# A change to a kernel

A Trainium2 kernel in Tile for eight cores. Each change is traced through the code before it is run; then its result is given, and at the end why.

## The inputs

From the reference program:

~~~python
D_MODEL = 1024
BATCH = 1
SEQ = 512
DEPTH = 1
D_MIX = D_MODEL
CONV_CH = D_MIX // 2
CONV_K = 31
SB_HEADS = 8
SB_HEAD_DIM = (D_MIX - CONV_CH) // SB_HEADS
SB_WIDTH = SB_HEADS * SB_HEAD_DIM
BLOCK_Q = 128
MEM_LEN = 256
MEM_HEADS = 4
MEM_HEAD_DIM = D_MODEL // MEM_HEADS
D_FF = ((8 * D_MODEL // 3 + 127) // 128) * 128
FFN_K = 3
IN_WIDTH = 2 * CONV_CH + 3 * SB_WIDTH
DEEPNORM_ALPHA = (2.0 * DEPTH) ** 0.25
DEEPNORM_BETA = (8.0 * DEPTH) ** -0.25
LN_EPS = 1e-5
kernel_name = "hybrid_conformer_stickbreak_deepnorm_trunk"
_drawn_inputs = setup_float32
def setup_float32(seed: int = 0) -> dict:
    key = jax.random.key(0)
    ks = jax.random.split(key, 32)
    nrm = lambda k, shape, s: jax.random.normal(k, shape, jnp.float32) * s
    gain = lambda k, n: 1.0 + 0.05 * jax.random.normal(k, (DEPTH, n), jnp.float32)
    bias = lambda k, n: 0.01 * jax.random.normal(k, (DEPTH, n), jnp.float32)
    col = jnp.arange(IN_WIDTH)
    v_scale = jnp.where(col >= 2 * CONV_CH + 2 * SB_WIDTH, DEEPNORM_BETA, 1.0).astype(jnp.float32)
    w_in = nrm(ks[2], (DEPTH, D_MODEL, IN_WIDTH), D_MODEL ** -0.5) * v_scale
    return {
        "x": nrm(ks[0], (BATCH, SEQ, D_MODEL), 1.0),
        "mem": nrm(ks[1], (BATCH, MEM_LEN, D_MODEL), 1.0),
        "w_in": w_in,
        "conv_w": nrm(ks[3], (DEPTH, CONV_K, CONV_CH), CONV_K ** -0.5),
        "conv_b": bias(ks[4], CONV_CH),
        "conv_ln_g": gain(ks[5], CONV_CH),
        "conv_ln_b": bias(ks[6], CONV_CH),
        "w_out": nrm(ks[7], (DEPTH, D_MIX, D_MODEL), D_MIX ** -0.5 * DEEPNORM_BETA),
        "ln1_g": gain(ks[8], D_MODEL),
        "ln1_b": bias(ks[9], D_MODEL),
        "mem_wq": nrm(ks[10], (DEPTH, D_MODEL, D_MODEL), D_MODEL ** -0.5),
        "mem_wk": nrm(ks[11], (DEPTH, D_MODEL, D_MODEL), D_MODEL ** -0.5),
        "mem_wv": nrm(ks[12], (DEPTH, D_MODEL, D_MODEL), D_MODEL ** -0.5 * DEEPNORM_BETA),
        "mem_wo": nrm(ks[13], (DEPTH, D_MODEL, D_MODEL), D_MODEL ** -0.5 * DEEPNORM_BETA),
        "ln2_g": gain(ks[14], D_MODEL),
        "ln2_b": bias(ks[15], D_MODEL),
        "ffn_up": nrm(ks[16], (DEPTH, D_MODEL, 2 * D_FF), D_MODEL ** -0.5),
        "ffn_conv_w": nrm(ks[17], (DEPTH, FFN_K, 2 * D_FF), FFN_K ** -0.5),
        "ffn_conv_b": bias(ks[18], 2 * D_FF),
        "ffn_down": nrm(ks[19], (DEPTH, D_FF, D_MODEL), D_FF ** -0.5 * DEEPNORM_BETA),
        "ln3_g": gain(ks[20], D_MODEL),
        "ln3_b": bias(ks[21], D_MODEL),
    }
def setup_float32(seed=0):
    import zlib
    import numpy as np
    out = dict(_drawn_inputs(seed))
    spreads = {}
    factors = {'conv_b': 8.0,
     'conv_ln_g': 4.317,
     'conv_ln_b': 31.294,
     'ln1_b': 5.465,
     'ln2_b': 5.506,
     'ffn_conv_b': 8.0,
     'ln3_b': 5.509}
    for name, (base, spread) in spreads.items():
        noise = np.random.default_rng([zlib.crc32(name.encode()), seed]).standard_normal(out[name].shape)
        drawn = base * np.exp(spread * noise) if base else spread * noise
        out[name] = __import__('jax').numpy.asarray(drawn.astype(out[name].dtype))
    for name, factor in factors.items():
        out[name] = (out[name] * factor).astype(out[name].dtype)
    return out
def setup_inputs():
    return {k: jnp.asarray(v).astype(jnp.bfloat16) for k, v in setup_float32(0).items()}
~~~

## The kernel

This version passes the check below.

~~~python
from concourse import mybir
import concourse.bass as bass
BF = mybir.dt.bfloat16
F32 = mybir.dt.float32
ACT = mybir.ActivationFunctionType
OP = mybir.AluOpType
AX = mybir.AxisListType
G8 = [list(range(8))]
ALL = ("core_a", "core_b", "hbm")
QUAD = ("core_a", "core_b")
ALPHA = 2.0 ** 0.25
EPS = 1e-5
LNEXP = "natural_log_exp_and_others"
TANH = "exp_and_others"
SILU = "silu_and_others"
def input_shard_spec():
    return {
        "mem": (None, "hbm", None),
        "mem_wk": (None, None, QUAD),
        "mem_wv": (None, None, QUAD),
        "conv_w": (None, None, ALL),
        "conv_b": (None, ALL),
        "ffn_down": (None, ALL, None),
    }
def kernel(tc, ins, outs):
    nc = tc.nc
    pid = nc.partition_id()
    out = outs[0]
    with (
        nc.allow_low_precision("bf16 activations"),
        nc.allow_non_contiguous_dma("sliced weights"),
        tc.sbuf_pool(name="sb", bufs=1) as sb,
        tc.psum_pool(name="ps", bufs=8) as ps,
    ):
        def bank(name):
            return ps.tile([128, 512], F32, name=name, tag="bank")
        def bankb(name):
            return ps.tile([128, 1024], BF, name=name, tag="bank")
        onesb = sb.tile([128, 128], BF, name="onesb")
        nc.vector.memset(onesb[:], 1.0)
        ident = sb.tile([128, 128], BF, name="ident")
        nc.gpsimd.affine_select(out=ident[:], in_=onesb[:], pattern=[[-1, 128]], compare_op=OP.is_equal,
                                fill=0.0, base=0, channel_multiplier=1)
        zer = sb.tile([128, 512], BF, name="zer")
        nc.vector.memset(zer[:], 0.0)
        def transpose(o, i, n):
            nc.tensor.transpose(o, i, ident[0:n, 0:n])
        def warm(n, src, name):
            p = bank(f"pw_{name}")
            for _ in range(n):
                nc.tensor.matmul(p[:], zer[:, 0:128], src, start=True, stop=True)
        x = sb.tile([128, 4, 1024], BF, name="x", tag="x")
        xin = ins["x"][0].rearrange("(t p) f -> p t f", p=128)
        win = sb.tile([128, 8, 5, 64], BF, name="win")
        wsrc = ins["w_in"][0].rearrange("(k p) (j c) -> p k j c", p=128, j=5)
        def ldw(eng, j):
            eng.dma_start(out=win[:, :, j], in_=wsrc[:, :, j, bass.ds(pid * 64, 64)])
        cw = sb.tile([16, 2, 64], BF, name="cw")
        nc.vector.memset(cw[:], 0.0)
        cwin = ins["conv_w"][0]
        cr = sb.tile([9, 2, 64], BF, name="cr")
        for t in range(2):
            nc.sync.dma_start(out=x[:, t], in_=xin[:, t])
        ldw(nc.scalar, 1)
        ldw(nc.scalar, 0)
        nc.scalar.dma_start(out=cw[0:15], in_=cwin[0:30].rearrange("(k two) c -> k two c", two=2))
        nc.scalar.dma_start(out=cw[15:16, 0], in_=cwin[30:31])
        nc.scalar.preload_act_table_set(TANH)
        for t in range(2, 4):
            nc.sync.dma_start(out=x[:, t], in_=xin[:, t])
        ldw(nc.sync, 2)
        ldw(nc.sync, 3)
        ldw(nc.sync, 4)
        nc.gpsimd.dma_start(out=cr[8:9], in_=ins["conv_b"][:, :].unsqueeze(1).broadcast_to([1, 2, 64]))
        nc.gpsimd.dma_start(out=cr[0:4], in_=ins["conv_ln_g"][0].rearrange("(h r c) -> r h c", h=2, c=64))
        nc.gpsimd.dma_start(out=cr[4:8], in_=ins["conv_ln_b"][0].rearrange("(h r c) -> r h c", h=2, c=64))
        vr = sb.tile([32, 128], BF, name="vr")
        for i, n in enumerate(["ln1_g", "ln1_b", "ln2_g", "ln2_b"]):
            nc.gpsimd.dma_start(out=vr[8 * i:8 * i + 8], in_=ins[n][0].rearrange("(r c) -> r c", c=128))
        fr = sb.tile([8, 352], BF, name="fr")
        for j in range(2):
            nc.gpsimd.dma_start(out=fr[3 * j:3 * j + 3],
                                in_=ins["ffn_conv_w"][0].rearrange("r (j c) -> j r c", j=2)[j, :, bass.ds(pid * 352, 352)])
        nc.gpsimd.dma_start(out=fr[6:8],
                            in_=ins["ffn_conv_b"][0].rearrange("(j c) -> j c", j=2)[:, bass.ds(pid * 352, 352)])
        chain = []
        def load(o, i, depth=2):
            d = nc.sync.dma_start(out=o, in_=i)
            if len(chain) >= depth:
                tc.add_manual_dep(d.ins, chain[-depth].ins.name,
                                  mybir.DependencyInfo(mybir.DependencyClass.Sync, mybir.DependencyReason.DATA),
                                  reason="keep the DMA queues short")
            chain.append(d)
            return d
        memn = sb.tile([128, 1024], BF, name="memn")
        wk = sb.tile([128, 8, 256], BF, name="wk", tag="wk")
        wv = sb.tile([128, 8, 256], BF, name="wv", tag="wv")
        wout = sb.tile([128, 8, 1024], BF, name="wout", tag="wout")
        wq = sb.tile([128, 8, 1024], BF, name="wq")
        wo = sb.tile([128, 8, 1024], BF, name="wo")
        load(memn[:], ins["mem"][0])
        load(wk[:], ins["mem_wk"][0].rearrange("(k p) d -> p k d", p=128))
        load(wv[:], ins["mem_wv"][0].rearrange("(k p) d -> p k d", p=128))
        wosrc = ins["w_out"][0].rearrange("(h s p) f -> h p s f", h=2, p=64)
        for q in range(2):
            for h in range(2):
                load(wout[64 * h:64 * h + 64, 4 * q:4 * q + 4], wosrc[h][:, 4 * q:4 * q + 4])
        for t, n in ((wq, "mem_wq"), (wo, "mem_wo")):
            for q in range(4):
                wl = load(t[:, 2 * q:2 * q + 2], ins[n][0].rearrange("(k p) d -> p k d", p=128)[:, 2 * q:2 * q + 2])
        wup = sb.tile([128, 8, 2, 352], BF, name="wup")
        wdn = sb.tile([128, 3, 1024], BF, name="wdn")
        usrc = ins["ffn_up"][0].rearrange("(k p) (j c) -> p k j c", p=128, j=2)
        for q in range(2):
            for j in range(2):
                load(wup[:, 4 * q:4 * q + 4, j], usrc[:, 4 * q:4 * q + 4, j, bass.ds(pid * 352, 352)])
        load(wdn[:, 0:2], ins["ffn_down"][0, 0:256].rearrange("(k p) f -> p k f", p=128))
        load(wdn[0:96, 2], ins["ffn_down"][0, 256:352])
        ln3 = sb.tile([64, 2, 1024], BF, name="ln3")
        for i, n in enumerate(["ln3_g", "ln3_b"]):
            load(ln3[:, i], ins[n][0].unsqueeze(0).broadcast_to([64, 1024]))
        ident2 = sb.tile([128, 128], BF, name="ident2")
        for a in range(2):
            for b in range(2):
                nc.vector.tensor_copy(out=ident2[64 * a:64 * a + 64, 64 * b:64 * b + 64],
                                      in_=ident[64 * a:64 * a + 64, 64 * a:64 * a + 64])
        nones = sb.tile([128, 128], BF, name="nones")
        nc.vector.memset(nones[:], -1.0)
        tri = sb.tile([128, 128], BF, name="tri")
        nc.gpsimd.affine_select(out=tri[:], in_=nones[:], pattern=[[-1, 128]], compare_op=OP.is_ge,
                                fill=0.0, base=0, channel_multiplier=1)
        mask = sb.tile([128, 128], BF, name="mask")
        nc.gpsimd.affine_select(out=mask[:], in_=zer[:, 0:128], pattern=[[1, 128]], compare_op=OP.is_gt,
                                fill=-1e30, base=0, channel_multiplier=-1)
        ones1k = sb.tile([128, 128], BF, name="ones1k")
        nc.vector.memset(ones1k[:], 1.0 / 1024)
        ones512 = sb.tile([128, 128], BF, name="ones512")
        nc.vector.memset(ones512[:], 1.0 / 512)
        onef = sb.tile([1, 1], F32, name="onef")
        nc.vector.memset(onef[:], 1.0)
        epsb = sb.tile([128, 1], F32, name="epsb")
        nc.vector.memset(epsb[:], EPS)
        nhalf = sb.tile([64, 1], F32, name="nhalf")
        nc.vector.memset(nhalf[:], -0.5)
        ahi = sb.tile([128, 128], BF, name="ahi")
        nc.vector.tensor_scalar(out=ahi[:], in0=ident[:], scalar1=ALPHA, scalar2=None, op0=OP.mult)
        alo = sb.tile([128, 128], BF, name="alo")
        nc.vector.scalar_tensor_tensor(out=alo[:], in0=ident[:], scalar=ALPHA, in1=ahi[:], op0=OP.mult, op1=OP.subtract)
        U = sb.tile([128, 544], BF, name="U")
        nc.vector.memset(U[:, 0:30], 0.0)
        nc.vector.memset(U[64:128, 541:544], 0.0)
        warm(5, zer[:], "w0")
        xT = sb.tile([128, 8, 512], BF, name="xT")
        for t in range(4):
            for hf in range(2):
                pt = bankb(f"pxt{t}{hf}")
                for kk in range(4):
                    k = 4 * hf + kk
                    transpose(pt[:, kk * 128:(kk + 1) * 128], x[:, t, k * 128:(k + 1) * 128], 128)
                src = pt[:, 0:512].rearrange("p (k c) -> p k c", k=4)
                dst = xT[:, 4 * hf:4 * hf + 4, t * 128:(t + 1) * 128]
                if hf == 0:
                    nc.vector.tensor_copy(out=dst, in_=src)
                else:
                    nc.scalar.copy(dst, src)
            if t < 2:
                warm(2, x[:, t, 0:512], f"x{t}")
        pv = bankb("pvec")
        transpose(pv[:, 0:16], cw[:].rearrange("k a c -> k (a c)"), 16)
        wtap = sb.tile([128, 16], F32, name="wtap")
        nc.vector.tensor_scalar(out=wtap[:], in0=pv[:, 0:16], scalar1=0.5, scalar2=None, op0=OP.mult)
        dg = sb.tile([128, 16, 128], BF, name="dg", tag="dg")
        for q in range(2):
            nc.gpsimd.tensor_tensor(
                out=dg[:, 8 * q:8 * q + 8], in0=ident2[:].unsqueeze(1).broadcast_to([128, 8, 128]),
                in1=wtap[:, 8 * q:8 * q + 8].unsqueeze(2).broadcast_to([128, 8, 128]), op=OP.mult)
        pgl = bank("pgl")
        pqk = bank("pqk")
        for hf in range(2):
            c = slice(hf * 256, hf * 256 + 256)
            for k in range(8):
                nc.tensor.matmul(pgl[:, c], win[:, k, 0:2].rearrange("p j c -> p (j c)"), xT[:, k, c],
                                 start=k == 0, stop=k == 7)
        for hf in range(2):
            c = slice(hf * 256, hf * 256 + 256)
            for k in range(8):
                nc.tensor.matmul(pqk[:, c], win[:, k, 2:4].rearrange("p j c -> p (j c)"), xT[:, k, c],
                                 start=k == 0, stop=k == 7)
        transpose(pv[:, 16:25], cr[:].rearrange("r h c -> r (h c)"), 9)
        cvec = sb.tile([128, 9], F32, name="cvec")
        nc.vector.tensor_copy(out=cvec[:], in_=pv[:, 16:25])
        pv2 = bankb("pvec2")
        transpose(pv2[:, 0:32], vr[:], 32)
        for i in range(3):
            n = 128 if i < 2 else 96
            transpose(pv2[0:n, 32 + 8 * i:40 + 8 * i], fr[:, i * 128:i * 128 + n], 8)
        vec = sb.tile([128, 32], F32, name="vec")
        nc.vector.tensor_copy(out=vec[:], in_=pv2[:, 0:32])
        fvec = sb.tile([128, 3, 8], F32, name="fvec")
        nc.vector.tensor_copy(out=fvec[:, 0:2], in_=pv2[:, 32:48].rearrange("p (i r) -> p i r", i=2))
        nc.vector.tensor_copy(out=fvec[0:96, 2], in_=pv2[0:96, 48:56])
        vb = sb.tile([128, 32], BF, name="vb")
        nc.vector.tensor_copy(out=vb[:], in_=pv2[:, 0:32])
        gcol = []
        for i in range(2):
            gc = sb.tile([128, 8, 33], BF, name=f"gcol{i}")
            nc.gpsimd.memset(gc[:], 0.0)
            nc.gpsimd.tensor_copy(out=gc[:, :, 0], in_=vb[:, 16 * i:16 * i + 8])
            nc.gpsimd.tensor_copy(out=gc[:, :, 32], in_=vb[:, 16 * i + 8:16 * i + 16])
            gcol.append(gc)
        xo = sb.tile([128, 8, 64], BF, name="xo")
        nc.vector.tensor_copy(out=xo[:], in_=xT[:, :, bass.ds(pid * 64, 64)])
        th = sb.tile([64, 512], F32, name="th")
        ti = nc.scalar.activation(th[:], pgl[64:128], ACT.Tanh, scale=0.5)
        with tc.issue_after(ti.ins):
            nc.scalar.preload_act_table_set(LNEXP)
        nc.vector.scalar_tensor_tensor(out=U[0:64, 30:542], in0=th[:], scalar=1.0, in1=pgl[0:64], op0=OP.add, op1=OP.mult)
        nc.vector.tensor_copy(out=U[64:128, 29:541], in_=U[0:64, 30:542])
        qT = sb.tile([64, 512], BF, name="qT")
        kT = sb.tile([64, 512], BF, name="kT")
        nc.scalar.mul(qT[:], pqk[0:64], 0.125)
        nc.vector.tensor_copy(out=kT[:], in_=pqk[64:128])
        pcv = bank("pcv")
        def conv(k0, k1):
            for k in range(k0, k1):
                nc.tensor.matmul(pcv[:], dg[:, k], U[:, 2 * k:2 * k + 512], start=k == 0, stop=k == 15)
        conv(0, 8)
        sps = {}
        zs = {}
        t1s = {}
        def softplus_tail(jb):
            t1 = t1s[jb]
            w = 512 - 128 * jb
            nc.scalar.activation(t1[:], t1[:], ACT.Ln, bias=1.0)
            sp = sb.tile([128, w], BF, name=f"sp{jb}")
            nc.vector.tensor_tensor(out=sp[:], in0=zs[jb][:, 0:w], in1=t1[:], op=OP.max)
            sps[jb] = sp
        for jb in (3, 2, 1, 0):
            w = 512 - 128 * jb
            z = bank(f"z{jb}")
            zs[jb] = z
            nc.tensor.matmul(z[:, 0:w], kT[:, jb * 128:(jb + 1) * 128], qT[:, jb * 128:512], start=True, stop=False)
            nc.tensor.matmul(z[:, 0:128], ident[:], mask[:], start=False, stop=True)
            t1 = sb.tile([128, w], F32, name=f"t1_{jb}")
            nc.vector.tensor_scalar(out=t1[:], in0=z[:, 0:w], scalar1=40.0, scalar2=None, op0=OP.min)
            nc.scalar.activation(t1[:], t1[:], ACT.Exp)
            t1s[jb] = t1
            if jb:
                softplus_tail(jb)
        def xchg(stream, *sends):
            with tc.collective(replica_groups=G8, shared_outs=[s[0] for s in sends], sems=len(sends),
                               stream=stream) as cc:
                incs = [cc.remote_dma_broadcast_einops(d, s, remote_sem=cc.sems[i], **pat)
                        for i, (d, s, pat) in enumerate(sends)]
                for i, (d, s, pat) in enumerate(sends):
                    cc.wait_inc(cc.sems[i], incs[i], acquire=[d])
        A2A = dict(rearrange="R p S t -> S p R t")
        conv(8, 16)
        ms = tc.manual_schedule(engines={mybir.EngineType.PE, mybir.EngineType.DVE, mybir.EngineType.Activation})
        ms.__enter__()
        pvv = bank("pvv")
        for t in range(4):
            for k in range(8):
                nc.tensor.matmul(pvv[:, t * 64:t * 64 + 64], xT[:, k, t * 128:(t + 1) * 128], win[:, k, 4],
                                 start=k == 0, stop=k == 7)
        ust = sb.tile([128, 8, 64], BF, name="ust")
        usi = nc.scalar.activation(ust[:].rearrange("p a b -> p (a b)"), pcv[:], ACT.Identity, bias=cvec[:, 8:9])
        softplus_tail(0)
        v = sb.tile([128, 4, 64], BF, name="v")
        nc.vector.tensor_copy(out=v[:], in_=pvv[:, 0:256].rearrange("p (t c) -> p t c", t=4))
        comb = sb.tile([128, 8, 64], BF, name="comb")
        urecv = sb.tile([128, 8, 64], BF, name="urecv")
        xchg("u", (urecv[:], ust[:], A2A))
        aT = {}
        pav = bank("pav")
        def accumulate(jb):
            w = 512 - 128 * jb
            z = zs[jb]
            for j2 in range(3, jb, -1):
                nc.tensor.matmul(z[:, (j2 - jb) * 128:w], nones[:], sps[j2][:], start=False, stop=False,
                                 skip_group_check=True)
            nc.tensor.matmul(z[:, 0:w], tri[:], sps[jb][:], start=False, stop=True, skip_group_check=True)
        def weigh(jb):
            w = 512 - 128 * jb
            a = sb.tile([128, w], BF, name=f"a{jb}")
            nc.scalar.activation(a[:], zs[jb][:, 0:w], ACT.Exp)
            aT[jb] = a
        def gather(jb):
            nc.tensor.matmul(pav[0:64, jb * 128:512], v[:, jb], aT[jb][:], start=jb == 3, stop=jb == 0,
                             skip_group_check=True)
        for jb in (3, 2, 1):
            accumulate(jb)
            weigh(jb)
        memT = sb.tile([128, 8, 128], BF, name="memT")
        pm = bankb("pm")
        for k in range(8):
            transpose(pm[:, k * 128:(k + 1) * 128], memn[:, k * 128:(k + 1) * 128], 128)
        gather(3)
        gather(2)
        accumulate(0)
        weigh(0)
        gather(1)
        nc.vector.tensor_copy(out=memT[:], in_=pm[:].rearrange("p (k c) -> p k c", k=8))
        gather(0)
        ast = sb.tile([128, 8, 64], BF, name="ast")
        def stat_mm(st, h, hq, ones, nk):
            for i, t in enumerate((h, hq)):
                for k in range(nk):
                    nc.tensor.matmul(st[:, 64 * i:64 * i + 64], ones, t[:, k], start=k == 0, stop=k == nk - 1)
        def moments(st, name):
            var = sb.tile([128, 64], F32, name=f"var_{name}")
            nc.scalar.activation(var[:], st[:, 0:64], ACT.Square)
            mean = sb.tile([128, 64], F32, name=f"mean_{name}")
            nc.vector.tensor_copy(out=mean[:], in_=st[:, 0:64])
            nc.vector.tensor_tensor(out=var[:], in0=st[:, 64:128], in1=var[:], op=OP.subtract)
            nc.vector.tensor_scalar(out=var[:], in0=var[:], scalar1=0.0, scalar2=None, op0=OP.max)
            lnv = sb.tile([128, 64], F32, name=f"lnv_{name}")
            rstd = sb.tile([128, 64], F32, name=f"rstd_{name}")
            nc.scalar.activation(lnv[:], var[:], ACT.Ln, bias=epsb[:])
            nc.scalar.activation(rstd[:], lnv[:], ACT.Exp, scale=-0.5)
            return mean, lnv, rstd
        def normalize(eng, o, h, mean, rstd, nk, g, b, name):
            def wide(a):
                return a[:].unsqueeze(1).broadcast_to([128, nk, 64])
            t = sb.tile([128, nk, 64], F32, name=f"nrm_{name}", tag="nrm", bufs=1)
            eng.tensor_tensor(out=t[:], in0=h, in1=wide(mean), op=OP.subtract)
            eng.tensor_tensor(out=t[:], in0=t[:], in1=wide(rstd), op=OP.mult)
            eng.tensor_tensor(out=t[:], in0=t[:], in1=g.unsqueeze(2).broadcast_to([128, nk, 64]), op=OP.mult)
            eng.tensor_tensor(out=o, in0=t[:], in1=b.unsqueeze(2).broadcast_to([128, nk, 64]), op=OP.add)
        uh = sb.tile([128, 4, 64], BF, name="uh")
        uq = sb.tile([128, 4, 64], BF, name="uq")
        nc.vector.tensor_copy(out=ast[64:128].rearrange("p a b -> p (a b)"), in_=pav[0:64])
        nc.vector.tensor_copy(out=uh[0:64], in_=urecv[0:64, 0:4])
        nc.vector.tensor_copy(out=uh[64:128], in_=urecv[64:128, 4:8])
        xchg("a", (comb[64:128], ast[64:128], A2A))
        nc.scalar.activation(uq[:], uh[:], ACT.Square)
        KT = sb.tile([128, 2, 128], BF, name="KT")
        pk = bank("pk")
        stc = bank("pst_cv")
        def keys(d):
            for k in range(8):
                nc.tensor.matmul(pk[:, d * 128:(d + 1) * 128], wk[:, k, d * 128:(d + 1) * 128], memT[:, k],
                                 start=k == 0, stop=k == 7)
        keys(0)
        stat_mm(stc, uh, uq, ones512[:], 4)
        keys(1)
        mean, _, rstd = moments(stc, "cv")
        VC = sb.tile([128, 256], BF, name="VC")
        pvm = bank("pvm")
        for k in range(8):
            nc.tensor.matmul(pvm[:, 0:256], memT[:, k], wv[:, k], start=k == 0, stop=k == 7)
        un = sb.tile([128, 4, 64], F32, name="un")
        normalize(nc.vector, un[:], uh[:], mean, rstd, 4, cvec[:, 0:4], cvec[:, 4:8], "cv")
        ue = sb.tile([128, 4, 64], F32, name="ue")
        nc.vector.tensor_scalar(out=ue[:], in0=un[:], scalar1=-1.0, scalar2=40.0, op0=OP.mult, op1=OP.min)
        nc.scalar.activation(ue[:], ue[:], ACT.Exp)
        nc.scalar.activation(ue[:], ue[:], ACT.Ln, bias=1.0)
        nc.scalar.activation(ue[:], ue[:], ACT.Exp, scale=-1.0)
        nc.vector.tensor_scalar(out=KT[:], in0=pk[:, 0:256].rearrange("p (d c) -> p d c", d=2), scalar1=1.0 / 16,
                                scalar2=None, op0=OP.mult)
        nc.vector.tensor_copy(out=VC[:], in_=pvm[:, 0:256])
        KTall = sb.tile([128, 8, 2, 128], BF, name="KTall")
        Vall = sb.tile([128, 8, 256], BF, name="Vall")
        xchg("K", (KTall[:], KT[:], dict(repeat="R p d m -> S p R d m")), (Vall[:], VC[:], dict(repeat="R p d -> S p R d")))
        for h in range(2):
            p = slice(64 * h, 64 * h + 64)
            nc.vector.tensor_tensor(out=comb[0:64, 4 * h:4 * h + 4], in0=un[p], in1=ue[p], op=OP.mult)
        def pair(name):
            return [bank(f"{name}{h}") for h in range(2)]
        def alpha_residual(ps2, t):
            for h in range(2):
                f = t[:, 4 * h:4 * h + 4].rearrange("p k t -> p (k t)")
                nc.tensor.matmul(ps2[h][:, 0:256], ahi[:], f, start=True, stop=False, skip_group_check=True)
                nc.tensor.matmul(ps2[h][:, 0:256], alo[:], f, start=False, stop=False, skip_group_check=True)
        def project(ps2, w, t, m0, first):
            for m in range(m0, m0 + 4):
                for c in range(8):
                    nc.tensor.matmul(ps2[m // 4][:, (m % 4) * 64:(m % 4) * 64 + 64], w[:, c, m * 128:(m + 1) * 128], t[:, c],
                                     start=first and m % 4 == 0 and c == 0, stop=m % 4 == 3 and c == 7,
                                     skip_group_check=True)
        pbq = bank("pbq")
        def bias_query(k0, k1):
            for k in range(k0, k1):
                for d in range(8):
                    nc.tensor.matmul(pbq[:, d * 33:d * 33 + 33], wq[:, k, d * 128:(d + 1) * 128], gcol[0][:, k],
                                     start=k == 0 and d == 0, stop=k == 7, skip_group_check=True)
        py = pair("py")
        alpha_residual(py, xo)
        bias_query(0, 4)
        project(py, wout, comb, 0, False)
        project(py, wout, comb, 4, False)
        def evacuate(ps2, gi, name):
            hg = sb.tile([128, 8, 64], BF, name=f"hg{name}")
            h = sb.tile([128, 8, 64], BF, name=f"h{name}")
            hq = sb.tile([128, 8, 64], BF, name=f"hq{name}")
            for q in range(2):
                c = slice(4 * q, 4 * q + 4)
                src = ps2[q][:, 0:256].rearrange("p (m t) -> p m t", m=4)
                nc.vector.tensor_tensor(out=hg[:, c], in0=src,
                                        in1=vec[:, gi + 4 * q:gi + 4 * q + 4].unsqueeze(2).broadcast_to([128, 4, 64]),
                                        op=OP.mult)
                nc.scalar.copy(h[:, c], src)
                nc.scalar.activation(hq[:, c], src, ACT.Square)
            return hg, h, hq
        hg1, h1, hq1 = evacuate(py, 0, "1")
        P = sb.tile([64, 4, 256], BF, name="P")
        mx = sb.tile([64, 4], F32, name="mx")
        nb = sb.tile([64, 4], F32, name="nb")
        sm = sb.tile([64, 4], F32, name="sm")
        bias_query(4, 8)
        bq = sb.tile([128, 8, 33], BF, name="bq")
        nc.vector.tensor_copy(out=bq[:], in_=pbq[:, 0:264].rearrange("p (d c) -> p d c", d=8))
        pq = pair("pq")
        project(pq, wq, hg1, 0, True)
        st1 = bank("pst_ln1")
        stat_mm(st1, h1, hq1, ones1k[:], 8)
        project(pq, wq, hg1, 4, True)
        qm = sb.tile([128, 8, 64], BF, name="qm")
        def query_out(q):
            nc.vector.tensor_copy(out=qm[:, 4 * q:4 * q + 4], in_=pq[q][:, 0:256].rearrange("p (d t) -> p d t", d=4))
        query_out(0)
        mean1, lnv1, rstd1 = moments(st1, "ln1")
        query_out(1)
        aug1 = sb.tile([64, 64], BF, name="aug1")
        nc.gpsimd.memset(aug1[:], 0.0)
        nc.vector.tensor_scalar(out=aug1[0:1], in0=mean1[0:1], scalar1=-1.0, scalar2=None, op0=OP.mult)
        nc.scalar.activation(aug1[32:33], lnv1[32:33], ACT.Exp, scale=0.5)
        GB = sb.tile([64, 8, 128], BF, name="GB")
        pgb = pair("pgb")
        for q in range(2):
            for h in range(2):
                for d in range(2):
                    c = 4 * q + 2 * h
                    nc.tensor.matmul(pgb[q][0:33, 256 * h:256 * h + 256], bq[:, c + d], KTall[:, c:c + 2, d],
                                     start=d == 0, stop=d == 1)
            nc.scalar.copy(GB[0:33, 4 * q:4 * q + 4], pgb[q][0:33].rearrange("p (r m) -> p r m", r=4))
        psc = pair("ps")
        def scores(q):
            for h in range(2):
                for d in range(2):
                    c = 4 * q + 2 * h
                    nc.tensor.matmul(psc[q][0:64, 256 * h:256 * h + 256], qm[:, c + d], KTall[:, c:c + 2, d],
                                     start=h == 0 and d == 0, stop=False, skip_group_check=True)
        scores(0)
        nc.tensor.matmul(st1[0:64, 128:129], rstd1[0:1], onef[:], start=True, stop=True)
        nc.tensor.matmul(psc[0][0:64], aug1[0:33], GB[0:33, 0:4], start=False, stop=True, skip_group_check=True)
        scores(1)
        nc.tensor.matmul(psc[1][0:64], aug1[0:33], GB[0:33, 4:8], start=False, stop=True, skip_group_check=True)
        rt = sb.tile([64, 2], F32, name="rt")
        nc.vector.tensor_copy(out=rt[:, 0:1], in_=st1[0:64, 128:129])
        nc.vector.tensor_scalar(out=rt[:, 1:2], in0=st1[0:64, 128:129], scalar1=-1.0, scalar2=None, op0=OP.mult)
        for q in range(2):
            nc.vector.tensor_reduce(out=mx[:, 2 * q:2 * q + 2], in_=psc[q][0:64].rearrange("p (h m) -> p h m", h=2),
                                    axis=AX.X, op=OP.max)
            nc.vector.tensor_scalar(out=nb[:, 2 * q:2 * q + 2], in0=mx[:, 2 * q:2 * q + 2], scalar1=rt[:, 1:2],
                                    scalar2=None, op0=OP.mult)
            for h in range(2):
                c = 2 * q + h
                nc.scalar.activation(P[:, c], psc[q][0:64, h * 256:(h + 1) * 256], ACT.Exp, scale=rt[:, 0:1],
                                     bias=nb[:, c:c + 1], accum_out=sm[:, c:c + 1])
        x1 = sb.tile([128, 8, 64], BF, name="x1")
        normalize(nc.gpsimd, x1[:], h1[:], mean1, rstd1, 8, vec[:, 0:8], vec[:, 8:16], "ln1")
        po = pair("po")
        warm(6, qm[:].rearrange("p k t -> p (k t)"), "sm")
        rs = sb.tile([64, 4], F32, name="rs")
        dgs = sb.tile([64, 4, 64], BF, name="dgs")
        PT = sb.tile([128, 8, 64], BF, name="PT")
        oT = sb.tile([128, 8, 64], BF, name="oT")
        pp = [bankb(f"pp{h}") for h in range(2)]
        prs = pair("prs")
        for q in range(2):
            for h in (2 * q, 2 * q + 1):
                for m in range(2):
                    c = 2 * (h % 2) + m
                    nc.tensor.transpose(pp[q][:, c * 64:(c + 1) * 64], P[:, h, m * 128:m * 128 + 128], ident[0:64, 0:64])
            nc.vector.tensor_copy(out=PT[:, 4 * q:4 * q + 4],
                                  in_=pp[q][:, 0:256].rearrange("p (c t) -> p c t", c=4))
            nc.vector.reciprocal(out=rs[:, 2 * q:2 * q + 2], in_=sm[:, 2 * q:2 * q + 2])
            for h in (2 * q, 2 * q + 1):
                nc.vector.tensor_scalar(out=dgs[:, h], in0=ident[0:64, 0:64], scalar1=rs[:, h:h + 1], scalar2=None,
                                        op0=OP.mult)
            nc.tensor.matmul(prs[q][:, 0:128], onesb[0:64], dgs[:, 2 * q:2 * q + 2], start=True, stop=True)
            for h in (2 * q, 2 * q + 1):
                for d in range(2):
                    c = 2 * (h % 2) + d
                    for m in range(2):
                        nc.tensor.matmul(prs[q][:, 128 + c * 64:192 + c * 64], Vall[:, 2 * h + m, d * 128:d * 128 + 128],
                                         PT[:, 2 * h + m], start=m == 0, stop=m == 1)
            rsb = sb.tile([128, 2, 64], F32, name=f"rsb{q}")
            nc.scalar.copy(rsb[:], prs[q][:, 0:128].rearrange("p (h t) -> p h t", h=2))
            nc.vector.tensor_tensor(out=oT[:, 4 * q:4 * q + 4].rearrange("p (h d) t -> p h d t", h=2),
                                    in0=prs[q][:, 128:384].rearrange("p (h d t) -> p h d t", h=2, d=2),
                                    in1=rsb[:].unsqueeze(2).broadcast_to([128, 2, 2, 64]), op=OP.mult)
        alpha_residual(po, x1)
        project(po, wo, oT, 0, False)
        project(po, wo, oT, 4, False)
        hg2, h2, hq2 = evacuate(po, 16, "2")
        X2 = [sb.tile([128, 8, 4, 64], BF, name=f"X2{h}", tag=("dg", "wqT")[h]) for h in range(2)]
        xchg("x2", *[(X2[h][:], hg2[:, 4 * h:4 * h + 4], dict(repeat="R p k t -> S p R k t")) for h in range(2)])
        st2 = bank("pst_ln2")
        stat_mm(st2, h2, hq2, ones1k[:], 8)
        mean2, lnv2, rstd2 = moments(st2, "ln2")
        aug2 = sb.tile([64, 64], BF, name="aug2")
        nc.gpsimd.memset(aug2[:], 0.0)
        nc.vector.tensor_scalar(out=aug2[0:1], in0=mean2[0:1], scalar1=-1.0, scalar2=None, op0=OP.mult)
        li = nc.scalar.activation(aug2[32:33], lnv2[32:33], ACT.Exp, scale=0.5)
        nc.scalar.preload_act_table_set(SILU)
        rall = sb.tile([128, 8, 64], F32, name="rall")
        augall = sb.tile([64, 8, 64], BF, name="augall")
        xchg("st", (rall[:], rstd2[:], dict(repeat="R p t -> S p R t")),
             (augall[:], aug2[:], dict(repeat="R p t -> S p R t")))
        x2 = sb.tile([128, 8, 64], BF, name="x2")
        normalize(nc.gpsimd, x2[:], h2[:], mean2, rstd2, 8, vec[:, 16:24], vec[:, 24:32], "ln2")
        GBW = sb.tile([64, 6, 128], BF, name="GBW")
        def fold_up():
            p = bank("pgw")
            for j in range(2):
                for i in range(3):
                    n = 128 if i < 2 else 96
                    c = (j * 3 + i) * 33
                    for k in range(8):
                        nc.tensor.matmul(p[0:n, c:c + 33], wup[:, k, j, i * 128:i * 128 + n], gcol[1][:, k],
                                         start=k == 0, stop=k == 7)
            gw = sb.tile([128, 6, 33], BF, name="gw")
            for j in range(2):
                nc.vector.tensor_copy(out=gw[:, 3 * j:3 * j + 2], in_=p[:, 99 * j:99 * j + 66].rearrange("p (i c) -> p i c", i=2))
                nc.vector.tensor_copy(out=gw[0:96, 3 * j + 2], in_=p[0:96, 99 * j + 66:99 * j + 99])
            return gw
        def fold_rows(gw):
            p2 = bankb("pgw2")
            for j in range(2):
                for i in range(3):
                    n = 128 if i < 2 else 96
                    transpose(p2[0:33, (j * 3 + i) * 128:(j * 3 + i) * 128 + n], gw[0:n, j * 3 + i], n)
            for j in range(2):
                c = 384 * j
                nc.scalar.copy(GBW[0:33, 3 * j:3 * j + 2], p2[0:33, c:c + 256].rearrange("p (i c) -> p i c", i=2))
                nc.scalar.copy(GBW[0:33, 3 * j + 2, 0:96], p2[0:33, c + 256:c + 352])
        act = sb.tile([128, 3, 512], BF, name="act")
        def up(i, j, p, n, half):
            for kk in range(4):
                k = half * 4 + kk
                nc.tensor.matmul(p[0:n], wup[:, k, j, i * 128:i * 128 + n], X2[half][:, :, kk], start=k == 0, stop=False)
            if half == 1:
                nc.tensor.matmul(p[0:n], GBW[0:33, j * 3 + i, 0:n], augall[0:33], start=False, stop=True)
        gw = fold_up()
        order = [(0, 1), (0, 0), (1, 1), (1, 0), (2, 1), (2, 0)]
        pus = {}
        for i, j in order[0:3]:
            pus[i, j] = bank(f"pu{i}{j}")
            up(i, j, pus[i, j], 128 if i < 2 else 96, 0)
        fold_rows(gw)
        ys = {}
        for q, (i, j) in enumerate(order):
            n = 128 if i < 2 else 96
            if q >= 3:
                pus[i, j] = bank(f"pu{i}{j}")
                up(i, j, pus[i, j], n, 0)
            p = pus[i, j]
            up(i, j, p, n, 1)
            def sc(r):
                c = j * 3 + r if r < 3 else 6 + j
                return fvec[0:n, i, c:c + 1]
            u = sb.tile([128, 514], BF, name=f"u{i}{j}", tag="u", bufs=3)
            nc.gpsimd.memset(u[:, 0:2], 0.0)
            nc.vector.tensor_tensor(out=u[0:n, 2:514], in0=p[0:n], in1=rall[0:n].rearrange("p r t -> p (r t)"), op=OP.mult)
            t1 = sb.tile([128, 512], BF, name=f"ta{i}{j}", tag="ffn", bufs=10)
            t = sb.tile([128, 512], BF, name=f"t{i}{j}", tag="ffn", bufs=10)
            t0 = sb.tile([128, 512], BF, name=f"tb{i}{j}", tag="ffn", bufs=10)
            nc.scalar.activation(t1[0:n], u[0:n, 1:513], ACT.Identity, scale=sc(1), bias=sc(3))
            nc.vector.tensor_scalar(out=t[0:n], in0=u[0:n, 2:514], scalar1=sc(2), scalar2=None, op0=OP.mult)
            nc.vector.tensor_scalar(out=t0[0:n], in0=u[0:n, 0:512], scalar1=sc(0), scalar2=None, op0=OP.mult)
            nc.vector.tensor_tensor(out=t[0:n], in0=t[0:n], in1=t0[0:n], op=OP.add)
            nc.vector.tensor_tensor(out=t[0:n], in0=t[0:n], in1=t1[0:n], op=OP.add)
            ys[j] = t
            if j == 1:
                g = sb.tile([128, 512], BF, name=f"g{i}", tag="ffn", bufs=10)
                nc.scalar.activation(g[0:n], t[0:n], ACT.Silu)
            else:
                nc.vector.tensor_tensor(out=act[0:n, i], in0=g[0:n], in1=t[0:n], op=OP.mult)
        st = [sb.tile([128, 8, 2, 64], BF, name=f"st{h}") for h in range(4)]
        pd = {}
        def down(ms_, i):
            n = 128 if i < 2 else 96
            for m in ms_:
                if m not in pd:
                    pd[m] = bank(f"pd{m}")
                nc.tensor.matmul(pd[m][:], wdn[0:n, i, m * 128:(m + 1) * 128], act[0:n, i], start=i == 0, stop=i == 2)
        down(range(6), 0)
        down(range(6), 1)
        down((6, 7), 0)
        down((6, 7), 1)
        down(range(8), 2)
        for m in range(8):
            p = pd[m]
            dst = st[m // 2][:, :, m % 2]
            if m % 2:
                nc.scalar.copy(dst, p[:].rearrange("p (s t) -> p s t", s=8))
            else:
                nc.vector.tensor_copy(out=dst, in_=p[:].rearrange("p (s t) -> p s t", s=8))
        ms.__exit__(None, None, None)
        rcvt = [sb.tile([128, 2, 8, 2, 64], BF, name=f"rcv{h}", tag=("wk", "wv")[h]) for h in range(2)]
        rcv = [rcvt[h // 2][:, h % 2] for h in range(4)]
        xchg("y", *[(rcv[h], st[h][:], dict(rearrange="R p S m t -> S p R m t")) for h in range(4)])
        o = sb.tile([64, 1024], BF, name="o")
        prs = [bank("pr0"), bank("pr1")]
        for h in range(2):
            for mm in range(4):
                m = h * 4 + mm
                dst = prs[h][0:64, mm * 128:(mm + 1) * 128]
                nc.tensor.matmul(dst, x2[:, m], ahi[:], start=mm == 0, stop=False, skip_group_check=True)
                nc.tensor.matmul(dst, x2[:, m], alo[:], start=False, stop=False, skip_group_check=True)
        for h in range(2):
            m0 = 4 * h
            for mm in range(4):
                dst = prs[h][0:64, mm * 128:(mm + 1) * 128]
                if mm % 2 == 0:
                    c = rcv[2 * h + mm // 2]
                    ya = sb.tile([128, 4, 2, 64], BF, name=f"ya{m0 + mm}")
                    nc.vector.tensor_tensor(out=ya[:], in0=c[:, 0:4], in1=c[:, 4:8], op=OP.add)
                for r in range(4):
                    nc.tensor.matmul(dst, ya[:, r, mm % 2], ident[:], start=False, stop=mm == 3 and r == 3,
                                     skip_group_check=True)
        bst = sb.tile([64, 2, 6], F32, name="bst")
        for h in range(2):
            nc.vector.bn_stats(out=bst[:, h], in_=prs[h][0:64])
        mv = sb.tile([64, 2], F32, name="mv")
        nc.vector.bn_aggr(out=mv[:], in_=bst[:])
        nc.vector.tensor_scalar(out=mv[:, 1:2], in0=mv[:, 1:2], scalar1=EPS, scalar2=None, op0=OP.add)
        rstd = sb.tile([64, 2], F32, name="rstd3")
        nc.gpsimd.tensor_tensor(out=rstd[:, 0:1], in0=mv[:, 1:2], in1=nhalf[:], op=OP.pow)
        nc.vector.tensor_scalar(out=rstd[:, 1:2], in0=mv[:, 0:1], scalar1=rstd[:, 0:1], scalar2=-1.0,
                                op0=OP.mult, op1=OP.mult)
        nc.scalar.activation(o[:, 0:512], prs[0][0:64], ACT.Identity, scale=rstd[:, 0:1], bias=rstd[:, 1:2])
        nc.vector.tensor_scalar(out=o[:, 512:1024], in0=prs[1][0:64], scalar1=rstd[:, 0:1], scalar2=rstd[:, 1:2],
                                op0=OP.mult, op1=OP.add)
        for h in range(2):
            oh = o[:, h * 512:(h + 1) * 512]
            nc.vector.tensor_tensor(out=oh, in0=oh, in1=ln3[:, 0, h * 512:(h + 1) * 512], op=OP.mult)
            nc.vector.tensor_tensor(out=oh, in0=oh, in1=ln3[:, 1, h * 512:(h + 1) * 512], op=OP.add)
        oall = sb.tile([64, 8, 1024], BF, name="oall", tag="wout")
        xchg("a", (oall[:], o[:], dict(repeat="R p f -> S p R f")))
        nc.sync.dma_start(out=out[0].rearrange("(r p) f -> p r f", p=64), in_=oall[:])
~~~

## The check

Each version is built for the chip and then run in the instruction-level simulator with its race detector on. The run must end, and the outputs must be finite and agree with the reference within bounds. A version can fail by a data race, a semaphore race, a deadlock, NaN or inf, wrong values, a read of memory that it has not written, or a refusal by the build. The simulator fills memory that was never written with NaN and refuses most reads of bytes that still belong to an earlier tile. Tile gives a tile its slot at its first write; tiles of one tag take their slots in the order in which the code first writes them, while other ready work may be reordered; a deadlock over slots is found when the kernel is built. The race detector takes semaphore waits and drains, with what follows from them, as order. Queue order serves between TensorE's matmuls and transposes, except in the row-tile case below; on another engine it does not order a compute instruction's write after an earlier compute instruction's read, whatever the distance. It also counts as data races, when nothing orders them, two engines on one PSUM bank and 32-partition quadrant, reads included; two matmuls from different row tiles of one tiling mode into one bank and quadrant; and two Pool instructions in which different Q7 cores both read or both write the same 16 partitions, the cores being counted from each operand's start partition. A wait on an engine's compute instruction covers its earlier compute instructions. Most reads of SBUF or PSUM bytes last written under another tensor's name are refused, padding included.

## Change 1, to the kernel above

~~~diff
--- before.py
+++ after.py
@@ -1,5 +1,7 @@
 from concourse import mybir
 import concourse.bass as bass
+from concourse.libnrt import PhysicalAddress
+from concourse.replica_groups import get_dma_mask_from_physical, logical_to_physical_core_id
 BF = mybir.dt.bfloat16
 F32 = mybir.dt.float32
 ACT = mybir.ActivationFunctionType
@@ -288,21 +290,6 @@
         def gather(jb):
             nc.tensor.matmul(pav[0:64, jb * 128:512], v[:, jb], aT[jb][:], start=jb == 3, stop=jb == 0,
                              skip_group_check=True)
-        for jb in (3, 2, 1):
-            accumulate(jb)
-            weigh(jb)
-        memT = sb.tile([128, 8, 128], BF, name="memT")
-        pm = bankb("pm")
-        for k in range(8):
-            transpose(pm[:, k * 128:(k + 1) * 128], memn[:, k * 128:(k + 1) * 128], 128)
-        gather(3)
-        gather(2)
-        accumulate(0)
-        weigh(0)
-        gather(1)
-        nc.vector.tensor_copy(out=memT[:], in_=pm[:].rearrange("p (k c) -> p k c", k=8))
-        gather(0)
-        ast = sb.tile([128, 8, 64], BF, name="ast")
         def stat_mm(st, h, hq, ones, nk):
             for i, t in enumerate((h, hq)):
                 for k in range(nk):
@@ -327,22 +314,37 @@
             eng.tensor_tensor(out=t[:], in0=t[:], in1=wide(rstd), op=OP.mult)
             eng.tensor_tensor(out=t[:], in0=t[:], in1=g.unsqueeze(2).broadcast_to([128, nk, 64]), op=OP.mult)
             eng.tensor_tensor(out=o, in0=t[:], in1=b.unsqueeze(2).broadcast_to([128, nk, 64]), op=OP.add)
+        for jb in (3, 2, 1):
+            accumulate(jb)
+            weigh(jb)
+        memT = sb.tile([128, 8, 128], BF, name="memT")
+        pm = bankb("pm")
+        for k in range(8):
+            transpose(pm[:, k * 128:(k + 1) * 128], memn[:, k * 128:(k + 1) * 128], 128)
+        gather(3)
+        gather(2)
+        accumulate(0)
         uh = sb.tile([128, 4, 64], BF, name="uh")
         uq = sb.tile([128, 4, 64], BF, name="uq")
-        nc.vector.tensor_copy(out=ast[64:128].rearrange("p a b -> p (a b)"), in_=pav[0:64])
+        ast = sb.tile([128, 8, 64], BF, name="ast")
+        nc.vector.tensor_copy(out=memT[:], in_=pm[:].rearrange("p (k c) -> p k c", k=8))
         nc.vector.tensor_copy(out=uh[0:64], in_=urecv[0:64, 0:4])
         nc.vector.tensor_copy(out=uh[64:128], in_=urecv[64:128, 4:8])
+        gather(1)
+        stc = bank("pst_cv")
+        weigh(0)
+        nc.scalar.activation(uq[:], uh[:], ACT.Square)
+        gather(0)
+        stat_mm(stc, uh, uq, ones512[:], 4)
+        nc.vector.tensor_copy(out=ast[64:128].rearrange("p a b -> p (a b)"), in_=pav[0:64])
         xchg("a", (comb[64:128], ast[64:128], A2A))
-        nc.scalar.activation(uq[:], uh[:], ACT.Square)
         KT = sb.tile([128, 2, 128], BF, name="KT")
         pk = bank("pk")
-        stc = bank("pst_cv")
         def keys(d):
             for k in range(8):
                 nc.tensor.matmul(pk[:, d * 128:(d + 1) * 128], wk[:, k, d * 128:(d + 1) * 128], memT[:, k],
                                  start=k == 0, stop=k == 7)
         keys(0)
-        stat_mm(stc, uh, uq, ones512[:], 4)
         keys(1)
         mean, _, rstd = moments(stc, "cv")
         VC = sb.tile([128, 256], BF, name="VC")
@@ -387,6 +389,7 @@
         py = pair("py")
         alpha_residual(py, xo)
         bias_query(0, 4)
+        warm(6, xT[:, 0], "cb")
         project(py, wout, comb, 0, False)
         project(py, wout, comb, 4, False)
         def evacuate(ps2, gi, name):
@@ -461,36 +464,51 @@
         x1 = sb.tile([128, 8, 64], BF, name="x1")
         normalize(nc.gpsimd, x1[:], h1[:], mean1, rstd1, 8, vec[:, 0:8], vec[:, 8:16], "ln1")
         po = pair("po")
-        warm(6, qm[:].rearrange("p k t -> p (k t)"), "sm")
+        warm(3, qm[:].rearrange("p k t -> p (k t)"), "sm")
         rs = sb.tile([64, 4], F32, name="rs")
         dgs = sb.tile([64, 4, 64], BF, name="dgs")
         PT = sb.tile([128, 8, 64], BF, name="PT")
         oT = sb.tile([128, 8, 64], BF, name="oT")
         pp = [bankb(f"pp{h}") for h in range(2)]
         prs = pair("prs")
-        for q in range(2):
+        def turn(q):
             for h in (2 * q, 2 * q + 1):
                 for m in range(2):
                     c = 2 * (h % 2) + m
                     nc.tensor.transpose(pp[q][:, c * 64:(c + 1) * 64], P[:, h, m * 128:m * 128 + 128], ident[0:64, 0:64])
             nc.vector.tensor_copy(out=PT[:, 4 * q:4 * q + 4],
                                   in_=pp[q][:, 0:256].rearrange("p (c t) -> p c t", c=4))
+        def sums(q):
             nc.vector.reciprocal(out=rs[:, 2 * q:2 * q + 2], in_=sm[:, 2 * q:2 * q + 2])
             for h in (2 * q, 2 * q + 1):
                 nc.vector.tensor_scalar(out=dgs[:, h], in0=ident[0:64, 0:64], scalar1=rs[:, h:h + 1], scalar2=None,
                                         op0=OP.mult)
-            nc.tensor.matmul(prs[q][:, 0:128], onesb[0:64], dgs[:, 2 * q:2 * q + 2], start=True, stop=True)
+        def mix(q):
             for h in (2 * q, 2 * q + 1):
                 for d in range(2):
                     c = 2 * (h % 2) + d
                     for m in range(2):
                         nc.tensor.matmul(prs[q][:, 128 + c * 64:192 + c * 64], Vall[:, 2 * h + m, d * 128:d * 128 + 128],
                                          PT[:, 2 * h + m], start=m == 0, stop=m == 1)
+        def spread(q):
+            nc.tensor.matmul(prs[q][:, 0:128], onesb[0:64], dgs[:, 2 * q:2 * q + 2], start=True, stop=True)
             rsb = sb.tile([128, 2, 64], F32, name=f"rsb{q}")
             nc.scalar.copy(rsb[:], prs[q][:, 0:128].rearrange("p (h t) -> p h t", h=2))
+            return rsb
+        def weighted(q, rsb):
             nc.vector.tensor_tensor(out=oT[:, 4 * q:4 * q + 4].rearrange("p (h d) t -> p h d t", h=2),
                                     in0=prs[q][:, 128:384].rearrange("p (h d t) -> p h d t", h=2, d=2),
                                     in1=rsb[:].unsqueeze(2).broadcast_to([128, 2, 2, 64]), op=OP.mult)
+        turn(0)
+        sums(0)
+        mix(0)
+        rsb0 = spread(0)
+        turn(1)
+        sums(1)
+        weighted(0, rsb0)
+        rsb1 = spread(1)
+        mix(1)
+        weighted(1, rsb1)
         alpha_residual(po, x1)
         project(po, wo, oT, 0, False)
         project(po, wo, oT, 4, False)
@@ -543,12 +561,12 @@
                 nc.tensor.matmul(p[0:n], wup[:, k, j, i * 128:i * 128 + n], X2[half][:, :, kk], start=k == 0, stop=False)
             if half == 1:
                 nc.tensor.matmul(p[0:n], GBW[0:33, j * 3 + i, 0:n], augall[0:33], start=False, stop=True)
-        gw = fold_up()
         order = [(0, 1), (0, 0), (1, 1), (1, 0), (2, 1), (2, 0)]
         pus = {}
         for i, j in order[0:3]:
             pus[i, j] = bank(f"pu{i}{j}")
             up(i, j, pus[i, j], 128 if i < 2 else 96, 0)
+        gw = fold_up()
         fold_rows(gw)
         ys = {}
         for q, (i, j) in enumerate(order):
@@ -634,10 +652,25 @@
         nc.scalar.activation(o[:, 0:512], prs[0][0:64], ACT.Identity, scale=rstd[:, 0:1], bias=rstd[:, 1:2])
         nc.vector.tensor_scalar(out=o[:, 512:1024], in0=prs[1][0:64], scalar1=rstd[:, 0:1], scalar2=rstd[:, 1:2],
                                 op0=OP.mult, op1=OP.add)
+        oall = sb.tile([64, 8, 1024], BF, name="oall", tag="wout")
+        halves = [slice(h * 512, (h + 1) * 512) for h in range(2)]
         for h in range(2):
-            oh = o[:, h * 512:(h + 1) * 512]
-            nc.vector.tensor_tensor(out=oh, in0=oh, in1=ln3[:, 0, h * 512:(h + 1) * 512], op=OP.mult)
-            nc.vector.tensor_tensor(out=oh, in0=oh, in1=ln3[:, 1, h * 512:(h + 1) * 512], op=OP.add)
-        oall = sb.tile([64, 8, 1024], BF, name="oall", tag="wout")
-        xchg("a", (oall[:], o[:], dict(repeat="R p f -> S p R f")))
-        nc.sync.dma_start(out=out[0].rearrange("(r p) f -> p r f", p=64), in_=oall[:])
+            nc.vector.tensor_tensor(out=o[:, halves[h]], in0=o[:, halves[h]], in1=ln3[:, 0, halves[h]], op=OP.mult)
+            nc.vector.tensor_tensor(out=o[:, halves[h]], in0=o[:, halves[h]], in1=ln3[:, 1, halves[h]], op=OP.add)
+        with tc.collective(replica_groups=G8, shared_outs=[oall[:]], sems=2, stream="o") as cc:
+            for arm in tc.SwitchCoreId([mybir.EngineType.Pool]):
+                base = arm.logical - arm.logical % 8
+                def phys(r):
+                    return logical_to_physical_core_id(base + r, arm.node_id_4)
+                to = PhysicalAddress.from_phys(phys(0), node_id=arm.node_id_4)
+                for h in range(2):
+                    cc.remote_dma(oall[:, arm.logical % 8, halves[h]], o[:, halves[h]], remote_sem=cc.sems[h],
+                                  pid=to.pnc, routing_id=to.rid,
+                                  dma_engine_mask=get_dma_mask_from_physical(int(arm) % 128, phys(0)))
+                if arm.logical % 8 == 0:
+                    total = sum(get_dma_mask_from_physical(phys(r), phys(0)).bit_count() for r in range(8))
+                    for h in range(2):
+                        cc.wait_inc(cc.sems[h], total, acquire=[oall[:, :, halves[h]]])
+        dst = out[0].rearrange("(r p) f -> p r f", p=64)
+        nc.sync.dma_start(out=dst[:, :, halves[0]], in_=oall[:, :, halves[0]])
+        nc.scalar.dma_start(out=dst[:, :, halves[1]], in_=oall[:, :, halves[1]])
~~~

### Trace

1. The hunks, in order.
   - Imports: `PhysicalAddress`, `get_dma_mask_from_physical`, `logical_to_physical_core_id`.
   - Attention tail: the jb loop, `memT`, `pm` and the gathers move below the helper definitions. The `uh` copies, the `uq` Square and `stat_mm(stc, ...)` move before the `ast` copy and `xchg("a", ...)`. Banks: z0, pm, pav, pst_cv, pk.
   - `warm(6, xT[:, 0], "cb")`: one new tile of tag "bank", before `project(py, ...)`.
   - Memory attention: warm 6 to 3; the q loop is split into turn, sums, mix, spread, weighted. Banks pp0, pp1, prs0, prs1.
   - `fold_up()` moves after three half-0 `up` calls. Banks pu01, pu00, pu11, pgw.
   - Tail: the broadcast of `o` on stream "a" becomes a `remote_dma` of two halves to one core on stream "o", with two semaphores. Then two output DMAs, on sync and scalar. Tile `oall`, tag "wout".

2. Attention tail, slots. PE, DVE and Activation keep code order under `tc.manual_schedule`. Does a first write need a slot whose release comes later in that order? First writes run pcv, z3, z2, z1, z0, pvv, pm, pav: eight tiles. The ninth is now pst_cv, which can take pcv's bank, last read by the `ust` activation long before. pk then takes z3's, released after `weigh(3)`, and pvm takes z2's. All these reads come earlier in code, so no slot cycle forms.

3. Attention tail, data. DVE order is memT copy, two `uh` copies, `ast` copy. Can the wait for `urecv` hold up something it needs? The "u" exchange sends `ust`, which reads only `pcv` and `cvec`, both earlier on every core. Exchange "a" is issued after "u", so no core waits on a later message. On Activation, `weigh(0)` needs `accumulate(0)` and precedes Square; `gather(0)` follows `weigh(0)` on PE. `stat_mm` needs `uq`, which follows. `moments` and `normalize` merely change places with their callers. Each operand has its writer first.

4. `warm(6, xT[:, 0], "cb")`. The moving operand is [128, 512] bf16 and the output is one 2 KiB bank. First writes after pvm are py0, py1, pbq, pw_cb. `pm` was last read by the `memT` copy, so its slot is free. Next come pq0, st1, pq1, pgb0, pgb1, psc0, psc1, pw_sm; pav was read by the `ast` copy, stc by `moments`, pk by the KT copy. All those reads are earlier. This closes.

5. Memory attention. First writes: pp0, prs0 (now by `mix(0)`), pp1, prs1 (by `spread(1)`), po0, po1. Of the tiles before them, st1 was read by the two `rt` operations and psc0 by the P activations, all earlier on their engines.
   For q=0 `mix` fills columns 128:384 and `spread` then runs with `start=True` on 0:128. Does that wipe the mix result? The Trainium skill (PSUM) states that `first_mm` clears the bits over the bank, not the data, and every mix group has already ended. So 128:384 keeps its values until `weighted(0, rsb0)`.
   For q=1, `rsb1` is read on Activation while `mix(1)` may write the same bank. Tile serialises any same-bank pair of two engines within a tile, so `mix(1)` waits for the copy. DVE order is PT0, rs 0, dgs0, PT1, rs 1, dgs1, weighted 0, weighted 1; PE's `spread(1)` needs dgs1 and `mix(1)` needs PT1. There is no cycle.

6. `fold_up` after the three `up` calls: first writes run st2, pu01, pu00, pu11, pgw, pgw2, then pu10, pu21, pu20, and the tiles before them are psc1, pw_sm, pp0, prs0, pp1, prs1, po0, po1. `evacuate` and `moments` read these earlier. `gw` is still assigned before `fold_rows(gw)`. The half-0 `up` calls need only `X2[0]`. This closes.

7. Tail, send side. `arm.logical % 8` gives the row; the destination is `oall[:, r, half]`, [64, 512], against `o[:, half]`, [64, 512]. The target is always `phys(0)`: `to = PhysicalAddress.from_phys(phys(0), ...)`. Row 0 goes from core 0 to itself, row 3 from core 3, row 7 from core 7. Each half of all eight rows lands on logical core 0 alone.

8. Tail, semaphore. On core 0 `total` sums the bit counts of the masks that the eight senders use for core 0, and each half has its own semaphore. If `int(arm) % 128` is the physical id, expected and sent counts agree. What `remote_dma` adds per engine is not printed. `cc.wait_inc` sits under `if arm.logical % 8 == 0`, so no other core waits for increments that never come. No hang shows here.

9. Tail, read side. Both output DMAs stand outside the switch:
   `nc.sync.dma_start(out=dst[:, :, halves[0]], in_=oall[:, :, halves[0]])` and its scalar twin. No condition on the core guards them, so all eight cores run them. Who writes `oall` on core 1? Before, `dict(repeat="R p f -> S p R f")` filled every core's `oall`. Now the sends name core 0 only; core 1 has no local write to `oall` either, and `acquire=` occurs only in arm 0.

10. What do those bytes hold on core 1? `oall` has tag "wout" and is [64, 8, 1024] bf16, 16384 bytes per partition; `wout` is [128, 8, 1024] bf16, also 16384 bytes. `wout` was loaded by four DMAs covering partitions 0:64 and 64:128. So on cores 1 to 7 the DMA reads partitions 0:64 last written under the name `wout`. Does `shared_outs=[oall[:]]` write anything? The printed lines show it only as a declaration; its effect on ownership is not printed. The check refuses most reads of bytes last written under another tensor's name. Were the read let through, those cores would put w_out weights into `out`, though whether outputs of cores other than 0 are compared is not stated.

11. On core 0 both DMAs follow the Pool wait through Tile's tracking, so its reads are sound.

12. Forecast. The on-chip reorderings close on slots, banks and data. The one fault is the unguarded read of `oall` on seven cores that receive nothing, certain on every schedule. The first failure should be a refused read of stale bytes at the sync or scalar output DMA on a core other than 0. What remains uncertain is whether the collective marks `oall` as written on every core.

Verdict before the run: it reads memory that it has not written, or goes out of bounds (chance of passing: 27 in 100).

### Result

The version read memory that it had not written, or went out of bounds.

~~~text
concourse.bass_interp.WorkerFailure: Worker process crashed during simulation: 2 (exit code 1), 3 (exit code 1), 4 (exit code 1), 5 (exit code 1), 7 (exit code 1), 8 (exit code 1)
Worker 2 raised RuntimeError: Attempt to read data for sbuf tensor oall_1373 (id: 162) accessed memory that's potentially conflicting with
- wout_145 (line 100, id: 18)
(The other workers' errors are in this exception's `raised`, and on stderr.)
~~~

## Trying a fix

Steps 9 and 10 found it: worker 2's refused read is of `oall_1373` (id 162), over bytes last written as `wout_145` (id 18, line 100), by the unguarded output DMAs. Only core 0 receives rows, so both DMAs must be limited to it; sending elsewhere would undo the gather.

~~~diff
--- before.py
+++ after.py
@@ -673,4 +673,5 @@
                         cc.wait_inc(cc.sems[h], total, acquire=[oall[:, :, halves[h]]])
         dst = out[0].rearrange("(r p) f -> p r f", p=64)
-        nc.sync.dma_start(out=dst[:, :, halves[0]], in_=oall[:, :, halves[0]])
-        nc.scalar.dma_start(out=dst[:, :, halves[1]], in_=oall[:, :, halves[1]])
+        with tc.If(pid < 1):
+            nc.sync.dma_start(out=dst[:, :, halves[0]], in_=oall[:, :, halves[0]])
+            nc.scalar.dma_start(out=dst[:, :, halves[1]], in_=oall[:, :, halves[1]])
~~~

The seven cores without received rows skip both reads. On core 0 the reads come after the join and wait for the announced `total`, which the join pads on the other cores. The new risks are that `out` stays unwritten on cores 1 to 7, should those outputs be compared, and how the conditional takes `pid`. A wrong increment per mask bit could also have been hidden. The gather itself suggests that core 0's output is the one that counts. Chance of passing: 66 in 100.

The patched version passed the check.

The run confirms that the guarded reads pass and that `out` may stay unwritten on cores 1 to 7; it does not show it on a chip, where the patched version was not run. The patch cures the fault: the seven cores no longer read `oall`. It keeps the gather, the halves and both queues, but the two DMAs become one conditional unit. "must be limited" is too strong: a local write to `oall` would also give the bytes an owner.

## Why change 1 failed

The rule is the check's: most reads of bytes last written under another tensor's name are refused. Before the change the broadcast `repeat="R p f -> S p R f"` wrote `oall` on every core, which made the same read sound.

By default `cc.wait_inc` declares a count and holds no engine. A read after the join waits for the largest count over the arms, and the join pads the other arms up to it, so a core that receives nothing can reach the read rather than hang. The message names six crashed workers: 2, 3, 4, 5, 7 and 8.

Core 0 receives all eight rows either way. Since the patched version passes with `out` unwritten on the other cores, the comparison evidently does not use their output. So on a chip the failing version would likely store leftover weights there with no complaint; that was not run.

The trace in hindsight. The forecast was right, and steps 9 and 10 decided it. The result settles step 10's doubt about `shared_outs`: for the check's rule on reads it does not count as a write. The patched version's pass settles its other doubt: the other cores' output is not needed. It also bears out step 8's `total`, since core 0's reads waited for it and the run ended.

Step 3's "merely change places with their callers" is false: the calls of `moments` and `normalize` stay below the definitions as before, and it is the attention tail that moves past them.

Step 6 is false in "`evacuate` and `moments` read these earlier": they read only po0, po1 and st2; psc1 is read by the P activations and the maximum, pp0 and pp1 by the `PT` copies, and prs0 and prs1 by `rsb` and `weighted`. "need only `X2[0]`" omits `wup`. Step 5's "`rsb1` is read on Activation" is false: Activation reads `prs[1]` there and writes `rsb1`.

Step 8's conclusion, that no other core waits for increments that never come, holds, but not for its reason: the `if` does not keep later reads of `oall` on the other cores from waiting. After the join they wait for the largest count, and the padding supplies it. Step 11's "Pool wait" is false: `wait_inc` executes nothing by default, and the wait falls on the two output DMAs, before sync and scalar issue them.

To carry over. When a broadcast is replaced by sends to one core, check every later unguarded read of the receive buffer on the cores that no longer receive, and whose tile last held its slot.
